# Full two-layer trunk kernel: modulation, four attention branches with gated merge, and a product-key expert FFN with dense expert sweep

A Trainium2 kernel in Tile, reviewed for correctness before it was run.

## The reference

~~~python
import math
import numpy as np
import jax
import jax.numpy as jnp
from jax import lax
D_MODEL = 1024
BATCH = 1
SEQ = 256
DEPTH = 2
GRID_W = 64
CTX_LEN = 256
Q_BLOCK = 128
EPS = 1e-6
ROPE_BASE = 10000.0
N_MOD = 6
N_BRANCHES = 4
BRANCH_WIDTH = 256
MLA_HEADS = 4
MLA_Q_RANK = 256
MLA_KV_RANK = 128
MLA_NOPE = 64
MLA_ROPE = 32
MLA_V = 64
NA_HEADS = 4
NA_HEAD_DIM = 64
NA_WIN_ROWS = 8
NA_WIN_COLS = 16
DIFF_HEADS = 4
DIFF_HALF = 32
DIFF_V = 2 * DIFF_HALF
GQA_Q_HEADS = 4
GQA_KV_HEADS = 2
GQA_HEAD_DIM = 64
PEER_HEADS = 8
PEER_NKEYS = 128
PEER_EXPERTS = PEER_NKEYS * PEER_NKEYS
PEER_QDIM = 256
PEER_TOPK = 16
PEER_CHUNK = 128
IN_SIZES = (
    MLA_Q_RANK, MLA_KV_RANK, MLA_ROPE,
    NA_HEADS * NA_HEAD_DIM, NA_HEADS * NA_HEAD_DIM, NA_HEADS * NA_HEAD_DIM,
    DIFF_HEADS * 2 * DIFF_HALF, DIFF_HEADS * 2 * DIFF_HALF, DIFF_HEADS * DIFF_V,
    GQA_Q_HEADS * GQA_HEAD_DIM, GQA_KV_HEADS * GQA_HEAD_DIM, GQA_KV_HEADS * GQA_HEAD_DIM,
)
IN_COLS = sum(IN_SIZES)
kernel_name = 'hybrid_latent_peer_trunk'
def rmsnorm(x, g):
    x32 = x.astype(jnp.float32)
    y = x32 * lax.rsqrt(jnp.mean(x32 * x32, axis=-1, keepdims=True) + EPS)
    return (y * g.astype(jnp.float32)).astype(x.dtype)
def modulate(x, shift, scale):
    return x * (1 + scale) + shift
def split_heads(t, n_heads):
    b, l, _ = t.shape
    return t.reshape(b, l, n_heads, -1).transpose(0, 2, 1, 3)
def merge_heads(t):
    b, h, l, d = t.shape
    return t.transpose(0, 2, 1, 3).reshape(b, l, h * d)
def split_cols(p):
    return jnp.split(p, np.cumsum(IN_SIZES)[:-1].tolist(), axis=-1)
def rope_1d(t, pos):
    d = t.shape[-1]
    inv_freq = jnp.power(ROPE_BASE, -jnp.arange(0, d, 2, dtype=jnp.float32) / d)
    ang = pos[:, None] * inv_freq[None, :]
    cos = jnp.cos(ang).astype(t.dtype)
    sin = jnp.sin(ang).astype(t.dtype)
    t1, t2 = t[..., : d // 2], t[..., d // 2:]
    return jnp.concatenate([t1 * cos - t2 * sin, t1 * sin + t2 * cos], axis=-1)
def axial_rope(t, rows, cols):
    h = t.shape[-1] // 2
    return jnp.concatenate([rope_1d(t[..., :h], rows), rope_1d(t[..., h:], cols)], axis=-1)
def sweep_query_blocks(f, *qs):
    l = qs[0].shape[-2]
    nb = l // Q_BLOCK
    def to_blocks(a):
        a = a.reshape(a.shape[:-2] + (nb, Q_BLOCK, a.shape[-1]))
        return jnp.moveaxis(a, -3, 0)
    out = lax.map(lambda blk: f(*blk), tuple(to_blocks(a) for a in qs))
    out = jnp.moveaxis(out, 0, -3)
    return out.reshape(out.shape[:-3] + (l, out.shape[-1]))
def attend(q, k, v, scale):
    s = jnp.einsum('bkgqd,bksd->bkgqs', q, k).astype(jnp.float32) * scale
    p = jax.nn.softmax(s, axis=-1).astype(v.dtype)
    return jnp.einsum('bkgqs,bksd->bkgqd', p, v)
def attend_latent_and_context(q_lat, k_lat, v_lat, q_ctx, k_ctx, v_ctx, scale):
    k_all = jnp.concatenate([k_lat, k_ctx], axis=2)
    v_all = jnp.concatenate([v_lat, v_ctx], axis=2)
    o_lat = sweep_query_blocks(lambda qb: attend(qb, k_all, v_all, scale), q_lat)
    o_ctx = None if q_ctx is None else attend(q_ctx, k_ctx, v_ctx, scale)
    return o_lat, o_ctx
def mla_mixer(pl, pc, rows, cols, q_norm, kv_norm, w_uq, w_ukv, with_ctx):
    def queries(q_c, rotate):
        q = split_heads(rmsnorm(q_c, q_norm) @ w_uq, MLA_HEADS)
        q_rope = q[..., MLA_NOPE:]
        if rotate:
            q_rope = axial_rope(q_rope, rows, cols)
        return jnp.concatenate([q[..., :MLA_NOPE], q_rope], axis=-1)[:, :, None]
    def keys_values(kv_c, k_r, rotate):
        kv = split_heads(rmsnorm(kv_c, kv_norm) @ w_ukv, MLA_HEADS)
        k_nope, v = kv[..., :MLA_NOPE], kv[..., MLA_NOPE:]
        k_rope = k_r[:, None]
        if rotate:
            k_rope = axial_rope(k_rope, rows, cols)
        k_rope = jnp.broadcast_to(k_rope, k_nope.shape[:-1] + (MLA_ROPE,))
        return jnp.concatenate([k_nope, k_rope], axis=-1), v
    q_lat = queries(pl[0], True)
    k_lat, v_lat = keys_values(pl[1], pl[2], True)
    k_ctx, v_ctx = keys_values(pc[1], pc[2], False)
    q_ctx = queries(pc[0], False) if with_ctx else None
    scale = (MLA_NOPE + MLA_ROPE) ** -0.5
    o_lat, o_ctx = attend_latent_and_context(q_lat, k_lat, v_lat, q_ctx, k_ctx, v_ctx, scale)
    o_ctx = merge_heads(o_ctx[:, :, 0]) if with_ctx else None
    return merge_heads(o_lat[:, :, 0]), o_ctx
def na_mixer(pl, pc, rpb, with_ctx):
    q, k, v = [split_heads(t, NA_HEADS) for t in pl]
    k_ctx, v_ctx = split_heads(pc[1], NA_HEADS), split_heads(pc[2], NA_HEADS)
    b, h, l, d = q.shape
    n_rows = l // GRID_W
    kr = min(NA_WIN_ROWS, n_rows)
    nc = NA_WIN_COLS
    scale = d ** -0.5
    q_g = q.reshape(b, h, n_rows, GRID_W, d)
    k_g = k.reshape(b, h, n_rows, GRID_W, d)
    v_g = v.reshape(b, h, n_rows, GRID_W, d)
    col_q = np.arange(GRID_W)
    col_start = np.clip(col_q - nc // 2, 0, GRID_W - nc)
    col_idx = col_start[:, None] + np.arange(nc)[None, :]
    col_off = col_idx - col_q[:, None] + (NA_WIN_COLS - 1)
    def row_block(args):
        r, q_r = args
        rs = jnp.clip(r - kr // 2, 0, n_rows - kr)
        k_rows = lax.dynamic_slice_in_dim(k_g, rs, kr, axis=2)
        v_rows = lax.dynamic_slice_in_dim(v_g, rs, kr, axis=2)
        k_win = k_rows[:, :, :, col_idx]
        v_win = v_rows[:, :, :, col_idx]
        row_off = rs + jnp.arange(kr) - r + (NA_WIN_ROWS - 1)
        bias = rpb[:, row_off[None, :, None], col_off[:, None, :]]
        s_loc = jnp.einsum('bhcd,bhicjd->bhcij', q_r, k_win).astype(jnp.float32) * scale
        s_loc = s_loc + bias.astype(jnp.float32)
        s_ctx = jnp.einsum('bhcd,bhsd->bhcs', q_r, k_ctx).astype(jnp.float32) * scale
        s = jnp.concatenate([s_loc.reshape(b, h, GRID_W, kr * nc), s_ctx], axis=-1)
        p = jax.nn.softmax(s, axis=-1).astype(v.dtype)
        p_loc = p[..., : kr * nc].reshape(b, h, GRID_W, kr, nc)
        p_ctx = p[..., kr * nc:]
        return (jnp.einsum('bhcij,bhicjd->bhcd', p_loc, v_win)
                + jnp.einsum('bhcs,bhsd->bhcd', p_ctx, v_ctx))
    o = lax.map(row_block, (jnp.arange(n_rows), jnp.moveaxis(q_g, 2, 0)))
    o_lat = merge_heads(jnp.moveaxis(o, 0, 2).reshape(b, h, l, d))
    o_ctx = None
    if with_ctx:
        q_ctx = split_heads(pc[0], NA_HEADS)[:, :, None]
        o_ctx = merge_heads(attend(q_ctx, k_ctx, v_ctx, scale)[:, :, 0])
    return o_lat, o_ctx
def diff_attend(q1, q2, k1, k2, v, lam, scale):
    s1 = jnp.einsum('bhqd,bhsd->bhqs', q1, k1).astype(jnp.float32) * scale
    s2 = jnp.einsum('bhqd,bhsd->bhqs', q2, k2).astype(jnp.float32) * scale
    p = jax.nn.softmax(s1, axis=-1) - lam * jax.nn.softmax(s2, axis=-1)
    return jnp.einsum('bhqs,bhsd->bhqd', p.astype(v.dtype), v)
def diff_mixer(pl, pc, rows, cols, lq1, lk1, lq2, lk2, subln, lam_init, with_ctx):
    q, k, v = [split_heads(t, DIFF_HEADS) for t in pl]
    q1 = axial_rope(q[..., :DIFF_HALF], rows, cols)
    q2 = axial_rope(q[..., DIFF_HALF:], rows, cols)
    k1 = axial_rope(k[..., :DIFF_HALF], rows, cols)
    k2 = axial_rope(k[..., DIFF_HALF:], rows, cols)
    kc = split_heads(pc[1], DIFF_HEADS)
    vc = split_heads(pc[2], DIFF_HEADS)
    kc1, kc2 = kc[..., :DIFF_HALF], kc[..., DIFF_HALF:]
    f32 = jnp.float32
    lam = (jnp.exp(jnp.sum(lq1.astype(f32) * lk1.astype(f32)))
           - jnp.exp(jnp.sum(lq2.astype(f32) * lk2.astype(f32))) + lam_init)
    scale = DIFF_HALF ** -0.5
    k1_all = jnp.concatenate([k1, kc1], axis=2)
    k2_all = jnp.concatenate([k2, kc2], axis=2)
    v_all = jnp.concatenate([v, vc], axis=2)
    o_lat = sweep_query_blocks(
        lambda a, b_: diff_attend(a, b_, k1_all, k2_all, v_all, lam, scale), q1, q2)
    def finish(o):
        return merge_heads(rmsnorm(o, subln) * (1 - lam_init))
    o_ctx = None
    if with_ctx:
        qc = split_heads(pc[0], DIFF_HEADS)
        o_ctx = finish(diff_attend(qc[..., :DIFF_HALF], qc[..., DIFF_HALF:], kc1, kc2, vc, lam, scale))
    return finish(o_lat), o_ctx
def gqa_mixer(pl, pc, rows, cols, q_norm, k_norm, with_ctx):
    group = GQA_Q_HEADS // GQA_KV_HEADS
    def group_q(q):
        b, h, l, d = q.shape
        return q.reshape(b, GQA_KV_HEADS, group, l, d)
    def ungroup(o):
        b, hk, g, l, d = o.shape
        return merge_heads(o.reshape(b, hk * g, l, d))
    q = axial_rope(rmsnorm(split_heads(pl[0], GQA_Q_HEADS), q_norm), rows, cols)
    k = axial_rope(rmsnorm(split_heads(pl[1], GQA_KV_HEADS), k_norm), rows, cols)
    v = split_heads(pl[2], GQA_KV_HEADS)
    k_ctx = rmsnorm(split_heads(pc[1], GQA_KV_HEADS), k_norm)
    v_ctx = split_heads(pc[2], GQA_KV_HEADS)
    q_ctx = group_q(rmsnorm(split_heads(pc[0], GQA_Q_HEADS), q_norm)) if with_ctx else None
    o_lat, o_ctx = attend_latent_and_context(group_q(q), k, v, q_ctx, k_ctx, v_ctx,
                                             GQA_HEAD_DIM ** -0.5)
    return ungroup(o_lat), (ungroup(o_ctx) if with_ctx else None)
def merge_branches(h, outs, w_branch, w_gate, b_gate, w_out):
    terms = [jax.nn.sigmoid(h @ w_gate[i] + b_gate[i]) * (o @ w_branch[i]) for i, o in enumerate(outs)]
    merged = terms[0]
    for t in terms[1:]:
        merged = merged + t
    return merged @ w_out
def peer_ffn(h, w_q, subkeys, u, v):
    b, l, d = h.shape
    tokens = h.reshape(-1, PEER_CHUNK, d)
    kk = PEER_TOPK
    def chunk(x_t):
        t = x_t.shape[0]
        q = (x_t @ w_q).reshape(t, PEER_HEADS, 2, PEER_QDIM // 2)
        s = jnp.einsum('thpd,hpnd->thpn', q, subkeys).astype(jnp.float32)
        s_top, i_top = lax.top_k(s, kk)
        cand = (s_top[:, :, 0, :, None] + s_top[:, :, 1, None, :]).reshape(t, PEER_HEADS, kk * kk)
        cand_idx = (i_top[:, :, 0, :, None] * PEER_NKEYS
                    + i_top[:, :, 1, None, :]).reshape(t, PEER_HEADS, kk * kk)
        best, pos = lax.top_k(cand, kk)
        experts = jnp.take_along_axis(cand_idx, pos, axis=-1)
        g = jax.nn.softmax(best, axis=-1).astype(x_t.dtype)
        u_sel = jnp.take(u, experts, axis=0)
        v_sel = jnp.take(v, experts, axis=0)
        a = jax.nn.gelu(jnp.einsum('td,thkd->thk', x_t, u_sel), approximate=False)
        return jnp.einsum('thk,thkd->td', g * a, v_sel)
    return lax.map(chunk, tokens).reshape(b, l, d)
def setup_inputs(seed: int = 0) -> dict:
    key = jax.random.key(seed)
    ks = iter(jax.random.split(key, 40))
    D = D_MODEL
    def nrm(shape, scale):
        return jax.random.normal(next(ks), shape, jnp.float32) * scale
    def gain(shape):
        return 1.0 + nrm(shape, 0.02)
    return {
        'x': nrm((BATCH, SEQ, D), 1.0),
        'c': nrm((BATCH, D), 1.0),
        'ctx': nrm((BATCH, CTX_LEN, D), 1.0),
        'c_ctx': nrm((D,), 1.0),
        'w_mod': nrm((DEPTH, D, N_MOD * D), 0.5 * D ** -0.5),
        'b_mod': nrm((DEPTH, N_MOD * D), 0.02),
        'norm_mix': gain((DEPTH, D)),
        'norm_ffn': gain((DEPTH, D)),
        'w_in': nrm((DEPTH, D, IN_COLS), D ** -0.5),
        'mla_q_norm': gain((DEPTH, MLA_Q_RANK)),
        'mla_kv_norm': gain((DEPTH, MLA_KV_RANK)),
        'mla_w_uq': nrm((DEPTH, MLA_Q_RANK, MLA_HEADS * (MLA_NOPE + MLA_ROPE)), MLA_Q_RANK ** -0.5),
        'mla_w_ukv': nrm((DEPTH, MLA_KV_RANK, MLA_HEADS * (MLA_NOPE + MLA_V)), MLA_KV_RANK ** -0.5),
        'na_rpb': nrm((DEPTH, NA_HEADS, 2 * NA_WIN_ROWS - 1, 2 * NA_WIN_COLS - 1), 0.5),
        'diff_lam_q1': nrm((DEPTH, DIFF_HALF), 0.1),
        'diff_lam_k1': nrm((DEPTH, DIFF_HALF), 0.1),
        'diff_lam_q2': nrm((DEPTH, DIFF_HALF), 0.1),
        'diff_lam_k2': nrm((DEPTH, DIFF_HALF), 0.1),
        'diff_subln': gain((DEPTH, DIFF_V)),
        'gqa_q_norm': gain((DEPTH, GQA_HEAD_DIM)),
        'gqa_k_norm': gain((DEPTH, GQA_HEAD_DIM)),
        'w_branch': nrm((DEPTH, N_BRANCHES, BRANCH_WIDTH, D), BRANCH_WIDTH ** -0.5),
        'w_gate': nrm((DEPTH, N_BRANCHES, D, D), D ** -0.5),
        'b_gate': nrm((DEPTH, N_BRANCHES, D), 0.02),
        'w_out': nrm((DEPTH, D, D), D ** -0.5),
        'peer_w_q': nrm((DEPTH, D, PEER_HEADS * PEER_QDIM), D ** -0.5),
        'peer_subkeys': nrm((DEPTH, PEER_HEADS, 2, PEER_NKEYS, PEER_QDIM // 2), (PEER_QDIM // 2) ** -0.5),
        'peer_u': nrm((DEPTH, PEER_EXPERTS, D), D ** -0.5),
        'peer_v': nrm((DEPTH, PEER_EXPERTS, D), 0.3),
        'final_norm': gain((D,)),
    }
def reference(x, c, ctx, c_ctx, w_mod, b_mod, norm_mix, norm_ffn, w_in,
              mla_q_norm, mla_kv_norm, mla_w_uq, mla_w_ukv, na_rpb,
              diff_lam_q1, diff_lam_k1, diff_lam_q2, diff_lam_k2, diff_subln,
              gqa_q_norm, gqa_k_norm, w_branch, w_gate, b_gate, w_out,
              peer_w_q, peer_subkeys, peer_u, peer_v, final_norm):
    l_lat = x.shape[1]
    pos = jnp.arange(l_lat)
    rows = (pos // GRID_W).astype(jnp.float32)
    cols = (pos % GRID_W).astype(jnp.float32)
    for l in range(DEPTH):
        with_ctx = l < DEPTH - 1
        mod_lat = (jax.nn.silu(c) @ w_mod[l] + b_mod[l])[:, None, :]
        mod_ctx = jax.nn.silu(c_ctx) @ w_mod[l] + b_mod[l]
        sh1, sc1, g1, sh2, sc2, g2 = jnp.split(mod_lat, N_MOD, axis=-1)
        csh1, csc1, cg1, csh2, csc2, cg2 = jnp.split(mod_ctx, N_MOD, axis=-1)
        h = modulate(rmsnorm(x, norm_mix[l]), sh1, sc1)
        hc = modulate(rmsnorm(ctx, norm_mix[l]), csh1, csc1)
        pl = split_cols(h @ w_in[l])
        pc = split_cols(hc @ w_in[l])
        outs = [
            mla_mixer(pl[0:3], pc[0:3], rows, cols, mla_q_norm[l], mla_kv_norm[l],
                      mla_w_uq[l], mla_w_ukv[l], with_ctx),
            na_mixer(pl[3:6], pc[3:6], na_rpb[l], with_ctx),
            diff_mixer(pl[6:9], pc[6:9], rows, cols, diff_lam_q1[l], diff_lam_k1[l],
                       diff_lam_q2[l], diff_lam_k2[l], diff_subln[l],
                       0.8 - 0.6 * math.exp(-0.3 * l), with_ctx),
            gqa_mixer(pl[9:12], pc[9:12], rows, cols, gqa_q_norm[l], gqa_k_norm[l], with_ctx),
        ]
        x = x + g1 * merge_branches(h, [o[0] for o in outs], w_branch[l], w_gate[l], b_gate[l], w_out[l])
        h = modulate(rmsnorm(x, norm_ffn[l]), sh2, sc2)
        x = x + g2 * peer_ffn(h, peer_w_q[l], peer_subkeys[l], peer_u[l], peer_v[l])
        if with_ctx:
            ctx = ctx + cg1 * merge_branches(hc, [o[1] for o in outs], w_branch[l], w_gate[l],
                                             b_gate[l], w_out[l])
            hc = modulate(rmsnorm(ctx, norm_ffn[l]), csh2, csc2)
            ctx = ctx + cg2 * peer_ffn(hc, peer_w_q[l], peer_subkeys[l], peer_u[l], peer_v[l])
    return rmsnorm(x, final_norm)
_drawn_inputs = setup_inputs
def setup_inputs(seed=0):
    import zlib
    import numpy as np
    out = dict(_drawn_inputs(seed))
    spreads = {}
    factors = {'norm_mix': 8.0,
     'norm_ffn': 5.199,
     'mla_q_norm': 8.0,
     'mla_kv_norm': 8.0,
     'na_rpb': 6.323,
     'diff_lam_q1': 7.227,
     'diff_lam_k1': 5.605,
     'diff_lam_q2': 4.812,
     'diff_lam_k2': 3.141,
     'diff_subln': 8.0,
     'gqa_q_norm': 8.0,
     'gqa_k_norm': 8.0,
     'b_gate': 8.0,
     'final_norm': 2.93}
    for name, (base, spread) in spreads.items():
        noise = np.random.default_rng([zlib.crc32(name.encode()), seed]).standard_normal(out[name].shape)
        drawn = base * np.exp(spread * noise) if base else spread * noise
        out[name] = jnp.asarray(drawn.astype(out[name].dtype))
    for name, factor in factors.items():
        out[name] = (out[name] * factor).astype(out[name].dtype)
    return out
~~~

## The kernel

A first version; none has passed the check yet.

The kernel runs the whole two-layer trunk on one core, keeping the latent and context tokens feature-major in a resident `X` tile. Large projections use a high/low float32r split with three products, which approaches fp32 accuracy at float32r matmul speed. Attention, norms and routing stay in fp32. The expert FFN evaluates every expert densely, builds the gate matrix from one-hot fp16 matmuls, and accumulates the value product in four PSUM banks across all 128 expert rows.

~~~python
import math
import numpy as np
import concourse.bass as bass
import concourse.tile as tile
from concourse import mybir
F32 = mybir.dt.float32
F32R = mybir.dt.float32r
F16 = mybir.dt.float16
U32 = mybir.dt.uint32
AF = mybir.ActivationFunctionType
OP = mybir.AluOpType
AX = mybir.AxisListType
PSUM = bass.MemoryType.PSUM
D = 1024
DT = 8
T = 256
DEPTH = 2
EPS = 1e-6
GRID_W = 64
NEG = -1.0e30
LAT = slice(0, 256)
CTX = slice(256, 512)
ALL = slice(0, 512)
NB = [16 // (a + 1) for a in range(16)]
OFF = [sum(NB[:a]) for a in range(17)]
NC_ = OFF[16]
TB = 8
GSCALE = 4096.0
class K:
    def __init__(self, tc, a, out):
        self.tc, self.nc, self.a, self.out = tc, tc.nc, a, out
        self.n_lo = 0
    def rsqrt(self, pool, out, ss, inv_n, tag):
        nc = self.nc
        shape = [out.shape[0]] + [int(s) for s in out.shape[1:]]
        v = pool.tile(shape, F32, name="rs_v", tag=tag + "v")
        t = pool.tile(shape, F32, name="rs_t", tag=tag + "t")
        nc.vector.tensor_scalar(v, ss, inv_n, EPS, op0=OP.mult, op1=OP.add)
        nc.scalar.activation(t, v, AF.Sqrt)
        nc.vector.reciprocal(out, t)
        nc.vector.tensor_mul(t, out, out)
        nc.vector.tensor_mul(t, t, v)
        nc.vector.tensor_scalar(t, t, -0.5, 1.5, op0=OP.mult, op1=OP.add)
        nc.vector.tensor_mul(out, out, t)
    def split(self, hi, lo, src, lo_engine=None):
        nc = self.nc
        nc.scalar.activation(hi, src, AF.Copy)
        (lo_engine or nc.vector).tensor_sub(lo, src, hi.bitcast(F32))
    def weights(self, pool, src, n, pool_share):
        nc = self.nc
        raw = pool.tile([128, n], F32, name="w_raw", tag="raw", bufs=3)
        nc.sync.dma_start(raw, src)
        hi = pool.tile([128, n], F32R, name="w_hi", tag="hi", bufs=2)
        lo = pool.tile([128, n], F32R, name="w_lo", tag="lo", bufs=2)
        self.n_lo += pool_share
        eng = nc.vector
        if self.n_lo >= 1.0:
            self.n_lo -= 1.0
            eng = nc.gpsimd
        self.split(hi, lo, raw, eng)
        return hi, lo, raw
    def mm(self, ps, hi, lo, xhi, xlo, nk, start=True, stop=True, w0=0):
        nc = self.nc
        n, i = 3 * nk, 0
        for kt in range(nk):
            w = hi[:, w0 + kt * 128:w0 + kt * 128 + 128]
            for x in (xhi, xlo):
                nc.tensor.matmul(ps, w, x(kt), start=start and i == 0, stop=False)
                i += 1
        for kt in range(nk):
            i += 1
            nc.tensor.matmul(ps, lo[:, w0 + kt * 128:w0 + kt * 128 + 128], xhi(kt), start=False,
                             stop=stop and i == n)
    def run(self):
        tc, nc, a = self.tc, self.nc, self.a
        with tc.tile_pool(name="const", bufs=1) as cp:
            self.consts(cp)
            self.X = cp.tile([128, DT, 512], F32, name="X")
            nc.sync.dma_start(self.X.rearrange("p a b -> p (a b)"), a["xT"])
            for l in range(DEPTH):
                self.mod(l, cp)
                self.mixers(l, cp)
                self.peer(l, 0, cp)
                if l < DEPTH - 1:
                    self.peer(l, 1, cp)
            self.final(cp)
    def consts(self, cp):
        nc, a = self.nc, self.a
        self.ident = cp.tile([128, 128], F32, name="ident")
        nc.sync.dma_start(self.ident, a["ident"])
        self.ones = cp.tile([128, 128], F32, name="ones")
        nc.vector.memset(self.ones, 1.0)
        self.cv = cp.tile([128, DT, 32], F32, name="cv")
        nc.vector.memset(self.cv, 0.0)
        craw = cp.tile([128, DT, 2], F32, name="craw")
        nc.sync.dma_start(craw.rearrange("p a b -> p (a b)"), a["cT"])
        nc.scalar.activation(self.cv[:, :, 0:2], craw, AF.Silu)
        self.modT = cp.tile([128, 48, 2], F32, name="modT")
        self.gsc = cp.tile([128, 2, DT, 2], F32, name="gsc")
        self.small = cp.tile([128, 48 + 16 + 32], F32, name="small")
    def mod(self, l, cp):
        tc, nc, a = self.tc, self.nc, self.a
        nc.sync.dma_start(self.small, a["small"][l])
        with (
            tc.tile_pool(name="modw", bufs=1) as wp,
            tc.tile_pool(name="modp", bufs=1, space=PSUM) as pp,
        ):
            for q in range(12):
                ps = pp.tile([128, 128], F32, name="mps", tag="mps", bufs=2)
                raws = []
                for g in range(4):
                    raw = wp.tile([128, 1024], F32, name="mraw", tag="mraw", bufs=12)
                    nc.sync.dma_start(raw, a["w_mod"][l, q * 4 + g])
                    raws.append(raw)
                for kt in range(DT):
                    for g in range(4):
                        nc.tensor.matmul(ps[g * 32:g * 32 + 32, :], self.cv[:, kt, :],
                                         raws[g][:, kt * 128:kt * 128 + 128],
                                         start=kt == 0, stop=kt == DT - 1, skip_group_check=True)
                rows = wp.tile([128, 128], F32, name="mrows", tag="mrows", bufs=2)
                nc.vector.tensor_copy(rows, ps)
                pt = pp.tile([128, 128], F32, name="mpt", tag="mpt", bufs=2)
                nc.tensor.transpose(pt, rows, self.ident)
                nc.vector.tensor_add(
                    self.modT[:, q * 4:q * 4 + 4, :],
                    pt.rearrange("p (g r) -> p g r", r=32)[:, :, 0:2],
                    self.small[:, q * 4:q * 4 + 4, None].to_broadcast([128, 4, 2]))
            for j, m in ((0, 1), (1, 4)):
                nc.vector.scalar_tensor_tensor(
                    self.gsc[:, j], self.modT[:, m * 8:m * 8 + 8, :], 1.0,
                    self.small[:, 48 + j * 8:56 + j * 8, None].to_broadcast([128, DT, 2]),
                    op0=OP.add, op1=OP.mult)
    def norm_mod(self, wk, psum, hi, lo, cols, j, m_shift, ps_tag):
        nc = self.nc
        n = cols.stop - cols.start
        ps = psum.tile([128, 512], F32, name="nps", tag=ps_tag)
        for dt in range(DT):
            sq = wk.tile([128, n], F32, name="nsq", tag="nsq", bufs=2)
            nc.scalar.activation(sq, self.X[:, dt, cols], AF.Square)
            nc.tensor.matmul(ps[:, :n], self.ones, sq, start=dt == 0, stop=dt == DT - 1)
        r = wk.tile([128, n], F32, name="nr", tag="nr")
        self.rsqrt(wk, r, ps[:, :n], 1.0 / D, "nrs")
        for dt in range(DT):
            h = wk.tile([128, n], F32, name="nh", tag="nsq", bufs=2)
            for s in range(2):
                c0, c1 = max(cols.start, s * T), min(cols.stop, s * T + T)
                if c0 >= c1:
                    continue
                hv = h[:, c0 - cols.start:c1 - cols.start]
                nc.vector.scalar_tensor_tensor(
                    hv, self.X[:, dt, c0:c1], self.gsc[:, j, dt, s:s + 1],
                    r[:, c0 - cols.start:c1 - cols.start], op0=OP.mult, op1=OP.mult)
                nc.scalar.activation(hv, hv, AF.Identity,
                                     bias=self.modT[:, m_shift * 8 + dt, s:s + 1])
            self.split(hi[:, dt, :], lo[:, dt, :], h)
    def mixers(self, l, cp):
        tc = self.tc
        with (
            tc.tile_pool(name="mixw", bufs=1) as wp,
            tc.tile_pool(name="mixh", bufs=1) as hp,
        ):
            hhi = hp.tile([128, DT, 512], F32R, name="hhi")
            hlo = hp.tile([128, DT, 512], F32R, name="hlo")
            othi = hp.tile([128, 8, 512], F32R, name="othi")
            otlo = hp.tile([128, 8, 512], F32R, name="otlo")
            with tc.tile_pool(name="mixa", bufs=1) as ap:
                P = self.project(l, wp, ap, hhi, hlo)
                self.attention(l, ap, P, othi, otlo)
            self.merge(l, wp, hhi, hlo, othi, otlo)
    def project(self, l, wp, ap, hhi, hlo):
        tc, nc, a = self.tc, self.nc, self.a
        last = l == DEPTH - 1
        P = {}
        with (
            tc.tile_pool(name="prj", bufs=1) as wk,
            tc.tile_pool(name="prjp", bufs=2, space=PSUM) as pp,
        ):
            self.norm_mod(wk, pp, hhi, hlo, ALL, 0, 0, "acc")
            cs = wk.tile([128, 4, 256], F32, name="cs")
            nc.sync.dma_start(cs.rearrange("p a b -> p (a b)"), a["rope"])
            rm = wk.tile([128, 3, 128], F32, name="rm")
            nc.sync.dma_start(rm.rearrange("p a b -> p (a b)"), a["rotm"])
            wu = wk.tile([128, 2 * 384 + 512], F32, name="wu")
            nc.sync.dma_start(wu, a["w_mla"][l])
            gains = wk.tile([128, 5], F32, name="gains")
            nc.sync.dma_start(gains, a["gains"][l])
            def xh(h, c):
                return lambda kt: h[:, kt, c]
            def proj(m, c):
                hi, lo, _ = self.weights(wp, a["w_in"][l, m], 1024, 0.4)
                ps = pp.tile([128, 512], F32, name="acc", tag="acc")
                n = c.stop - c.start
                self.mm(ps[:, :n], hi, lo, xh(hhi, c), xh(hlo, c), DT)
                return ps[:, :n]
            def rope(t, k):
                ps = pp.tile([128, 512], F32, name="aux", tag="aux")
                nc.tensor.matmul(ps[:, :T], rm[:, k, :], t[:, LAT], start=True, stop=True)
                u = wk.tile([128, T], F32, name="ru", tag="ru", bufs=2)
                nc.vector.tensor_mul(u, ps[:, :T], cs[:, 2 * k + 1, :])
                nc.vector.tensor_mul(t[:, LAT], t[:, LAT], cs[:, 2 * k, :])
                nc.vector.tensor_add(t[:, LAT], t[:, LAT], u)
            def headnorm(ts, gs, mat, inv_n):
                n = ts[0].shape[1]
                ps = pp.tile([128, 512], F32, name="aux", tag="aux")
                for i, t in enumerate(ts):
                    sq = wk.tile([128, n], F32, name="hsq", tag="nsq", bufs=2)
                    nc.scalar.activation(sq, t, AF.Square)
                    nc.tensor.matmul(ps[:, :n], mat, sq, start=i == 0, stop=i == len(ts) - 1)
                r = wk.tile([128, n], F32, name="hr", tag="nr")
                self.rsqrt(wk, r, ps[:, :n], inv_n, "nrs")
                for t, g in zip(ts, gs):
                    nc.vector.scalar_tensor_tensor(t, t, g, r, op0=OP.mult, op1=OP.mult)
            qc = LAT if last else ALL
            qn = qc.stop
            spec = [("ql", 2, qc), ("kvl", 1, ALL), ("kr", 1, ALL), ("naq", 2, qc), ("nak", 2, ALL),
                    ("dq", 2, qc), ("dk", 2, ALL), ("gq", 2, qc), ("gk", 1, ALL)]
            m = 0
            for name, cnt, c in spec:
                for i in range(cnt):
                    ps = proj(m, c)
                    m += 1
                    pool = wk if name in ("ql", "kvl") else ap
                    t = pool.tile([128, c.stop], F32, name=f"{name}{i}")
                    nc.scalar.activation(t, ps, AF.Copy, scale=0.125 if name == "naq" else 1.0)
                    P[name, i] = t
            V = ap.tile([128, 4, 640 + 256], F32, name="V")
            for i in range(5):
                ps = proj(m, ALL)
                m += 1
                t = wk.tile([128, 512], F32, name="vT", tag="vT", bufs=2)
                nc.vector.tensor_copy(t, ps)
                pt = pp.tile([128, 512], F32, name="aux", tag="aux")
                for k in range(4):
                    nc.tensor.transpose(pt[:, k * 128:k * 128 + 128], t[:, k * 128:k * 128 + 128],
                                        self.ident)
                nc.scalar.activation(V[:, :, i * 128:i * 128 + 128],
                                     pt.rearrange("p (k c) -> p k c", k=4), AF.Copy)
            P["V"] = V
            headnorm([P["ql", 0], P["ql", 1]], [gains[:, 0:1], gains[:, 1:2]], self.ones, 1.0 / 256)
            headnorm([P["kvl", 0]], [gains[:, 2:3]], self.ones, 1.0 / 128)
            for nm, g in ((("gq", 0), 3), (("gq", 1), 3), (("gk", 0), 4)):
                headnorm([P[nm]], [gains[:, g:g + 1]], rm[:, 2, :], 1.0 / 64)
            for i in range(3):
                ps = pp.tile([128, 512], F32, name="acc", tag="acc")
                for kt in range(2):
                    nc.tensor.matmul(ps[:, :qn], wu[:, kt * 384 + i * 128:kt * 384 + i * 128 + 128],
                                     P["ql", kt], start=kt == 0, stop=kt == 1)
                t = ap.tile([128, qn], F32, name=f"mq{i}")
                nc.scalar.activation(t, ps[:, :qn], AF.Copy)
                P["mq", i] = t
            for i in range(2):
                ps = pp.tile([128, 512], F32, name="acc", tag="acc")
                nc.tensor.matmul(ps, wu[:, 768 + i * 128:768 + i * 128 + 128], P["kvl", 0],
                                 start=True, stop=True)
                t = ap.tile([128, 512], F32, name=f"mk{i}")
                nc.scalar.activation(t, ps, AF.Copy)
                P["mk", i] = t
            for k in range(4):
                ps = pp.tile([128, 512], F32, name="acc", tag="acc")
                nc.tensor.matmul(ps[:, :256], P["kvl", 0][:, k * 128:k * 128 + 128],
                                 wu[:, 1024:1280], start=True, stop=True)
                nc.vector.tensor_copy(V[:, k, 640:896], ps[:, :256])
            rope(P["mq", 2], 0)
            rope(P["kr", 0], 0)
            for nm in (("dq", 0), ("dq", 1), ("dk", 0), ("dk", 1)):
                rope(P[nm], 0)
            for nm in (("gq", 0), ("gq", 1), ("gk", 0)):
                rope(P[nm], 1)
        return P
    def attention(self, l, ap, P, othi, otlo):
        tc, nc, a = self.tc, self.nc, self.a
        last = l == DEPTH - 1
        lam_init = 0.8 - 0.6 * math.exp(-0.3 * l)
        V = P["V"]
        with (
            tc.tile_pool(name="att", bufs=1) as wk,
            tc.tile_pool(name="attp", bufs=2, space=PSUM) as pp,
        ):
            bias = wk.tile([128, 2, 4, 256], F32, name="bias")
            nc.sync.dma_start(bias.rearrange("p a b c -> p (a b c)"), a["na_bias"][l])
            lv = wk.tile([128, 4, 32], F32, name="lv")
            nc.sync.dma_start(lv.rearrange("p a b -> p (a b)"),
                              a["lam"][l:l + 1].to_broadcast([128, 128]))
            sub = wk.tile([128, 64], F32, name="sub")
            nc.sync.dma_start(sub, a["subln"][l:l + 1].to_broadcast([128, 64]))
            nc.vector.tensor_scalar(sub, sub, 1.0 - lam_init, None, op0=OP.mult)
            lp = wk.tile([128, 2, 32], F32, name="lp")
            for i in range(2):
                nc.vector.tensor_mul(lp[:, i], lv[:, 2 * i], lv[:, 2 * i + 1])
            ls = wk.tile([128, 2], F32, name="ls")
            nc.vector.tensor_reduce(ls, lp, axis=AX.X, op=OP.add)
            nc.scalar.activation(ls, ls, AF.Exp)
            lam = wk.tile([128, 1], F32, name="lam")
            nc.vector.tensor_sub(lam, ls[:, 0:1], ls[:, 1:2])
            nc.vector.tensor_scalar(lam, lam, lam_init, None, op0=OP.add)
            od = wk.tile([128, 4, 256], F32, name="od")
            def softmax(s, nk, scale, su):
                mx = wk.tile([128, 1], F32, name="mx", tag="mx", bufs=4)
                nc.vector.tensor_reduce(mx, s, axis=AX.X, op=OP.max)
                nm = wk.tile([128, 1], F32, name="nm", tag="nm", bufs=4)
                nc.vector.tensor_scalar(nm, mx, -scale, None, op0=OP.mult)
                e = wk.tile([128, 512], F32, name="e", tag="e", bufs=4)
                nc.scalar.activation(e[:, :nk], s, AF.Exp, bias=nm, scale=scale, accum_out=su)
                return e
            def pv(o, e, kts, vc):
                pt = pp.tile([128, 512], F32, name="pt", tag="pt")
                n = len(kts)
                for i in range(n):
                    nc.tensor.transpose(pt[:, i * 128:i * 128 + 128], e[:, i * 128:i * 128 + 128],
                                        self.ident)
                p = wk.tile([128, 512], F32, name="p", tag="p", bufs=3)
                nc.scalar.activation(p[:, :n * 128], pt[:, :n * 128], AF.Copy)
                for i, k in enumerate(kts):
                    nc.tensor.matmul(o, p[:, i * 128:i * 128 + 128], V[:, k, vc:vc + 64],
                                     start=i == 0, stop=i == n - 1)
            def store(i, qt, osb):
                pt = pp.tile([128, 256], F32, name="ot", tag="ot")
                for k in range(2):
                    nc.tensor.transpose(pt[:, k * 128:k * 128 + 128], osb[:, k * 128:k * 128 + 128],
                                        self.ident)
                pv_ = pt.rearrange("p (k t) -> p k t", k=2)
                c = slice(qt * 128, qt * 128 + 128)
                self.split(othi[:, 2 * i:2 * i + 2, c], otlo[:, 2 * i:2 * i + 2, c], pv_)
            for qt in range(2 if last else 4):
                lat = qt < 2
                kc = ALL if lat else CTX
                kts = [0, 1, 2, 3] if lat else [2, 3]
                nk = 128 * len(kts)
                q = slice(qt * 128, qt * 128 + 128)
                for br in range(4):
                    o = pp.tile([128, 4, 64], F32, name="o", tag="ot")
                    su = wk.tile([128, 4], F32, name="su", tag="su", bufs=3)
                    for h in range(4):
                        r0 = 64 * (h % 2)
                        s = pp.tile([128, 512], F32, name="s", tag="s", bufs=4)
                        sv = s[:, :nk]
                        if br == 0:
                            nc.tensor.matmul(sv, P["mq", h // 2][r0:r0 + 64, q],
                                             P["mk", h // 2][r0:r0 + 64, kc], start=True, stop=False)
                            nc.tensor.matmul(sv, P["mq", 2][h * 32:h * 32 + 32, q],
                                             P["kr", 0][h * 32:h * 32 + 32, kc], start=False,
                                             stop=True)
                            e = softmax(sv, nk, 96.0 ** -0.5, su[:, h:h + 1])
                            pv(o[:, h], e, kts, 640 + h * 64)
                        elif br == 1:
                            nc.tensor.matmul(sv, P["naq", h // 2][r0:r0 + 64, q],
                                             P["nak", h // 2][r0:r0 + 64, kc], start=True, stop=True)
                            if lat:
                                nc.vector.tensor_add(s[:, :256], s[:, :256], bias[:, qt, h, :])
                            e = softmax(sv, nk, 1.0, su[:, h:h + 1])
                            pv(o[:, h], e, kts, h * 64)
                        elif br == 2:
                            es, rs = [], []
                            for z in range(2):
                                if z:
                                    s = pp.tile([128, 512], F32, name="s", tag="s", bufs=4)
                                    sv = s[:, :nk]
                                rr = slice(r0 + 32 * z, r0 + 32 * z + 32)
                                nc.tensor.matmul(sv, P["dq", h // 2][rr, q], P["dk", h // 2][rr, kc],
                                                 start=True, stop=True)
                                u = wk.tile([128, 1], F32, name="u", tag="u", bufs=4)
                                es.append(softmax(sv, nk, 32.0 ** -0.5, u))
                                v = wk.tile([128, 1], F32, name="v", tag="v", bufs=4)
                                nc.vector.reciprocal(v, u)
                                rs.append(v)
                            nc.vector.tensor_scalar(es[1][:, :nk], es[1][:, :nk], rs[1], lam,
                                                    op0=OP.mult, op1=OP.mult)
                            nc.vector.scalar_tensor_tensor(es[0][:, :nk], es[0][:, :nk], rs[0],
                                                           es[1][:, :nk], op0=OP.mult,
                                                           op1=OP.subtract)
                            pv(o[:, h], es[0], kts, 256 + h * 64)
                        else:
                            kv = h // 2
                            rr = slice(64 * kv, 64 * kv + 64)
                            nc.tensor.matmul(sv, P["gq", h % 2][rr, q], P["gk", 0][rr, kc],
                                             start=True, stop=True)
                            e = softmax(sv, nk, 0.125, su[:, h:h + 1])
                            pv(o[:, h], e, kts, 512 + kv * 64)
                    if br == 2:
                        nc.vector.tensor_copy(od[:, qt].rearrange("p (h c) -> p h c", h=4), o)
                        continue
                    rc = wk.tile([128, 4], F32, name="rc", tag="rc", bufs=3)
                    nc.vector.reciprocal(rc, su)
                    osb = wk.tile([128, 256], F32, name="osb", tag="osb", bufs=2)
                    nc.vector.tensor_mul(osb.rearrange("p (h c) -> p h c", h=4), o,
                                         rc[:, :, None].to_broadcast([128, 4, 64]))
                    store(br, qt, osb)
            nq = 2 if last else 4
            odv = od[:, :nq].rearrange("p q (h c) -> p (q h) c", h=4)
            sq = wk.tile([128, nq * 4, 64], F32, name="osq")
            nc.vector.tensor_mul(sq, odv, odv)
            ss = wk.tile([128, nq * 4], F32, name="oss")
            nc.vector.tensor_reduce(ss, sq, axis=AX.X, op=OP.add)
            r = wk.tile([128, nq * 4], F32, name="or")
            self.rsqrt(wk, r, ss, 1.0 / 64, "ors")
            nc.vector.tensor_mul(odv, odv, r[:, :, None].to_broadcast([128, nq * 4, 64]))
            nc.vector.tensor_mul(odv, odv, sub[:, None, :].to_broadcast([128, nq * 4, 64]))
            for qt in range(nq):
                store(2, qt, od[:, qt])
    def merge(self, l, wp, hhi, hlo, othi, otlo):
        tc, nc, a = self.tc, self.nc, self.a
        c = LAT if l == DEPTH - 1 else ALL
        n = c.stop
        with (
            tc.tile_pool(name="mrg", bufs=1) as wk,
            tc.tile_pool(name="mrgp", bufs=2, space=PSUM) as pp,
        ):
            mhi = wk.tile([128, DT, n], F32R, name="mhi")
            mlo = wk.tile([128, DT, n], F32R, name="mlo")
            for dt in range(DT):
                mg = wk.tile([128, n], F32, name="mg", tag="mg", bufs=2)
                for i in range(4):
                    hi, lo, _ = self.weights(wp, a["w_gb"][l, i * 8 + dt], 1280, 0.4)
                    g = pp.tile([128, 512], F32, name="g", tag="g")[:, :n]
                    self.mm(g, hi, lo, lambda kt: hhi[:, kt, c], lambda kt: hlo[:, kt, c], DT)
                    sg = wk.tile([128, n], F32, name="sg", tag="sg", bufs=2)
                    nc.scalar.activation(sg, g, AF.Sigmoid,
                                         bias=self.small[:, 64 + i * 8 + dt:65 + i * 8 + dt])
                    b = pp.tile([128, 512], F32, name="b", tag="b")[:, :n]
                    self.mm(b, hi, lo, lambda kt: othi[:, 2 * i + kt, c],
                            lambda kt: otlo[:, 2 * i + kt, c], 2, w0=1024)
                    if i == 0:
                        nc.vector.tensor_mul(mg, b, sg)
                    else:
                        nc.vector.tensor_mul(sg, b, sg)
                        nc.vector.tensor_add(mg, mg, sg)
                self.split(mhi[:, dt, :], mlo[:, dt, :], mg)
            for dt in range(DT):
                hi, lo, _ = self.weights(wp, a["w_out"][l, dt], 1024, 0.4)
                o = pp.tile([128, 512], F32, name="g", tag="g")[:, :n]
                self.mm(o, hi, lo, lambda kt: mhi[:, kt, :], lambda kt: mlo[:, kt, :], DT)
                for s in range(n // T):
                    cc = slice(s * T, s * T + T)
                    nc.vector.scalar_tensor_tensor(
                        self.X[:, dt, cc], o[:, cc], self.modT[:, 2 * 8 + dt, s:s + 1],
                        self.X[:, dt, cc], op0=OP.mult, op1=OP.add)
    def peer(self, l, s, cp):
        tc, nc, a = self.tc, self.nc, self.a
        c = slice(s * T, s * T + T)
        with (
            tc.tile_pool(name="prw", bufs=1) as wp,
            tc.tile_pool(name="prh", bufs=1) as hp,
            tc.tile_pool(name="prp", bufs=2, space=PSUM) as pp,
        ):
            hhi = hp.tile([128, DT, T], F32R, name="phhi")
            hlo = hp.tile([128, DT, T], F32R, name="phlo")
            i1T = hp.tile([128, T], F16, name="i1T")
            i2T = hp.tile([128, T], F16, name="i2T")
            gA = hp.tile([128, T], F16, name="gA")
            gB = hp.tile([128, T], F16, name="gB")
            park = [hp.tile([128, 64, T], F32, name="park0"), None]
            iotaT = hp.tile([128, 128, TB], F16, name="iotaT")
            nc.sync.dma_start(iotaT.rearrange("p a b -> p (a b)"), a["iotaT"])
            vacc = [pp.tile([128, 2, T], F32, name=f"vacc{i}", bufs=1) for i in range(4)]
            def u_step(half, j):
                hi, lo, _ = self.weights(wp, a["u"][l, half * 64 + j], 1024, 0.6)
                ps = pp.tile([128, 512], F32, name="acc", tag="acc")[:, :T]
                self.mm(ps, hi, lo, lambda kt: hhi[:, kt, :], lambda kt: hlo[:, kt, :], DT)
                nc.scalar.activation(park[half][:, j, :], ps, AF.Gelu)
            def g_step(half, t0):
                w0 = half * 64
                tt = slice(t0, t0 + TB)
                p2 = hp.tile([128, 128, TB], F16, name="p2", tag="p2", bufs=1)
                nc.vector.tensor_tensor(p2, iotaT, i2T[:, None, tt].to_broadcast([128, 128, TB]),
                                        op=OP.is_equal)
                p1 = hp.tile([128, 64, TB], F16, name="p1", tag="p1", bufs=1)
                nc.vector.tensor_tensor(p1, iotaT[:, w0:w0 + 64, :],
                                        i1T[:, None, tt].to_broadcast([128, 64, TB]),
                                        op=OP.is_equal)
                pa = hp.tile([128, 64, TB], F16, name="pa", tag="pa", bufs=1)
                pb = hp.tile([128, 64, TB], F16, name="pb", tag="pb", bufs=1)
                nc.vector.tensor_mul(pa, p1, gA[:, None, tt].to_broadcast([128, 64, TB]))
                nc.vector.tensor_mul(pb, p1, gB[:, None, tt].to_broadcast([128, 64, TB]))
                for b in range(TB // 8):
                    ps = pp.tile([128, 8, 64], F32, name="gps", tag="gps")
                    for t in range(8):
                        k = b * 8 + t
                        nc.tensor.matmul(ps[:, t, :], p2[:, :, k], pa[:, :, k], start=True,
                                         stop=False)
                        nc.tensor.matmul(ps[:, t, :], p2[:, :, k], pb[:, :, k], start=False,
                                         stop=True)
                    w = park[half][:, :, t0 + b * 8:t0 + b * 8 + 8].rearrange("p j t -> p t j")
                    nc.vector.scalar_tensor_tensor(w, ps, 1.0 / GSCALE, w, op0=OP.mult,
                                                   op1=OP.mult)
            def v_step(half, j):
                hi, lo, _ = self.weights(wp, a["v"][l, half * 64 + j], 1024, 0.6)
                whi = hp.tile([128, T], F32R, name="whi", tag="whi", bufs=2)
                wlo = hp.tile([128, T], F32R, name="wlo", tag="wlo", bufs=2)
                self.split(whi, wlo, park[half][:, j, :])
                first, end = half == 0 and j == 0, half == 1 and j == 63
                for dt in range(DT):
                    o = vacc[dt // 2][:, dt % 2, :]
                    w = slice(dt * 128, dt * 128 + 128)
                    nc.tensor.matmul(o, hi[:, w], whi, start=first and dt % 2 == 0, stop=False,
                                     skip_group_check=True)
                    nc.tensor.matmul(o, hi[:, w], wlo, start=False, stop=False,
                                     skip_group_check=True)
                for dt in range(DT):
                    o = vacc[dt // 2][:, dt % 2, :]
                    w = slice(dt * 128, dt * 128 + 128)
                    nc.tensor.matmul(o, lo[:, w], whi, start=False, stop=end and dt % 2 == 1,
                                     skip_group_check=True)
            with tc.tile_pool(name="prk", bufs=1) as wk:
                self.route(l, s, c, wp, wk, pp, hhi, hlo, i1T, i2T, gA, gB)
            for j in range(64):
                u_step(0, j)
            with tc.tile_pool(name="prk1", bufs=1) as kp:
                park[1] = kp.tile([128, 64, T], F32, name="park1")
                ng = T // TB
                for j in range(64):
                    u_step(1, j)
                    if j % (64 // ng) == 64 // ng - 1:
                        g_step(0, j // (64 // ng) * TB)
                for j in range(64):
                    v_step(0, j)
                    if j % (64 // ng) == 64 // ng - 1:
                        g_step(1, j // (64 // ng) * TB)
                for j in range(64):
                    v_step(1, j)
                for dt in range(DT):
                    nc.vector.scalar_tensor_tensor(
                        self.X[:, dt, c], vacc[dt // 2][:, dt % 2, :],
                        self.modT[:, 5 * 8 + dt, s:s + 1], self.X[:, dt, c], op0=OP.mult,
                        op1=OP.add)
    def route(self, l, s, c, wp, wk, pp, hhi, hlo, i1T, i2T, gA, gB):
        nc, a = self.nc, self.a
        self.norm_mod(wk, pp, hhi, hlo, c, 1, 3, "acc")
        val = [wk.tile([128, 16, 16], F32, name=f"val{i}") for i in range(2)]
        idx = [wk.tile([128, 16, 16], U32, name=f"idx{i}") for i in range(2)]
        for m in range(16):
            hi, lo, _ = self.weights(wp, a["w_q"][l, m], 1024, 0.4)
            sk = wk.tile([128, 128], F32, name="sk", tag="sk", bufs=2)
            nc.sync.dma_start(sk, a["subk"][l, m])
            ps = pp.tile([128, 512], F32, name="acc", tag="acc")[:, :T]
            self.mm(ps, hi, lo, lambda kt: hhi[:, kt, :], lambda kt: hlo[:, kt, :], DT)
            q = wk.tile([128, T], F32, name="q", tag="q", bufs=2)
            nc.scalar.activation(q, ps, AF.Copy)
            sp = pp.tile([128, 512], F32, name="gps", tag="gps")[:, :T]
            for t in range(2):
                nc.tensor.matmul(sp[:, t * 128:t * 128 + 128], q[:, t * 128:t * 128 + 128], sk,
                                 start=True, stop=True)
            sc = wk.tile([128, T], F32, name="sc", tag="sc", bufs=2)
            nc.scalar.activation(sc, sp, AF.Copy)
            for t in range(2):
                sv = sc[:, t * 128:t * 128 + 128]
                self.top16(wk, sv, val[t][:, m, :], idx[t][:, m, :], 128)
        idxf = wk.tile([128, 16, 16], F32, name="idxf", bufs=2)
        for t in range(2):
            v = val[t].rearrange("p (h z) k -> p h z k", z=2)
            nc.vector.tensor_copy(idxf, idx[t])
            x = idxf.rearrange("p (h z) k -> p h z k", z=2)
            cand = wk.tile([128, 8, NC_], F32, name="cand", tag="cand")
            ce = wk.tile([128, 8, NC_], F32, name="ce", tag="ce")
            for A in range(9):
                if A < 8:
                    n, o = NB[A], OFF[A]
                    v1 = v[:, :, 0, A:A + 1].to_broadcast([128, 8, n])
                    x1 = x[:, :, 0, A:A + 1].to_broadcast([128, 8, n])
                    v2, x2 = v[:, :, 1, :n], x[:, :, 1, :n]
                else:
                    n, o = 8, OFF[8]
                    v1, x1 = v[:, :, 0, 8:16], x[:, :, 0, 8:16]
                    v2 = v[:, :, 1, 0:1].to_broadcast([128, 8, n])
                    x2 = x[:, :, 1, 0:1].to_broadcast([128, 8, n])
                nc.vector.tensor_add(cand[:, :, o:o + n], v1, v2)
                nc.vector.scalar_tensor_tensor(ce[:, :, o:o + n], x1, 128.0, x2, op0=OP.mult,
                                               op1=OP.add)
            best = wk.tile([128, 8, 16], F32, name="best", tag="best")
            pos = wk.tile([128, 8, 16], U32, name="pos", tag="pos")
            for h in range(8):
                self.top16(wk, cand[:, h, :], best[:, h, :], pos[:, h, :], NC_)
            g = wk.tile([128, 8, 16], F32, name="g", tag="g")
            nc.vector.tensor_sub(g, best, best[:, :, 0:1].to_broadcast([128, 8, 16]))
            nc.scalar.activation(g, g, AF.Exp)
            gs = wk.tile([128, 8], F32, name="gs", tag="gs")
            nc.vector.tensor_reduce(gs, g, axis=AX.X, op=OP.add)
            nc.vector.reciprocal(gs, gs)
            nc.vector.tensor_mul(g, g, gs[:, :, None].to_broadcast([128, 8, 16]))
            posf = wk.tile([128, 8, 16], F32, name="posf", tag="posf")
            nc.vector.tensor_copy(posf, pos)
            ef = wk.tile([128, 8, 16], F32, name="ef", tag="ef")
            for h in range(8):
                oh = wk.tile([128, 16, NC_], F32, name="oh", tag="oh")
                nc.vector.tensor_tensor(oh, posf[:, h, :, None].to_broadcast([128, 16, NC_]),
                                        self.iota50(wk)[:, None, :].to_broadcast([128, 16, NC_]),
                                        op=OP.is_equal)
                nc.vector.tensor_mul(oh, oh, ce[:, h, None, :].to_broadcast([128, 16, NC_]))
                nc.vector.tensor_reduce(ef[:, h, :], oh, axis=AX.X, op=OP.add)
            ei = wk.tile([128, 128], U32, name="ei", tag="ei")
            e2 = wk.tile([128, 2, 128], U32, name="e2", tag="e2")
            nc.vector.tensor_copy(ei, ef.rearrange("p h k -> p (h k)"))
            nc.vector.tensor_scalar(e2[:, 0], ei, 7, None, op0=OP.logical_shift_right)
            nc.vector.tensor_scalar(e2[:, 1], ei, 127, None, op0=OP.bitwise_and)
            e2f = wk.tile([128, 2, 128], F32, name="e2f", tag="e2f")
            nc.vector.tensor_copy(e2f, e2)
            ps = pp.tile([128, 512], F32, name="gps", tag="gps")
            nc.tensor.transpose(ps[:, 0:128], e2f[:, 0], self.ident)
            nc.tensor.transpose(ps[:, 128:256], e2f[:, 1], self.ident)
            nc.tensor.transpose(ps[:, 256:384], g.rearrange("p h k -> p (h k)"), self.ident)
            tt = slice(t * 128, t * 128 + 128)
            nc.vector.tensor_copy(i1T[:, tt], ps[:, 0:128])
            nc.vector.tensor_copy(i2T[:, tt], ps[:, 128:256])
            gT = wk.tile([128, 128], F32, name="gT", tag="gT")
            nc.vector.tensor_scalar(gT, ps[:, 256:384], GSCALE, None, op0=OP.mult)
            nc.vector.tensor_copy(gA[:, tt], gT)
            nc.vector.tensor_sub(gB[:, tt], gT, gA[:, tt])
    def iota50(self, wk):
        if getattr(self, "_i50", None) is None or self._i50[0] is not wk:
            t = wk.tile([128, NC_], F32, name="i50")
            self.nc.gpsimd.iota(t, pattern=[[1, NC_]], base=0, channel_multiplier=0,
                                allow_small_or_imprecise_dtypes=True)
            self._i50 = (wk, t)
        return self._i50[1]
    def top16(self, wk, src, val, idx, n):
        nc = self.nc
        nc.vector.max(val[:, 0:8], src)
        nc.vector.max_index(idx[:, 0:8], val[:, 0:8], src)
        rest = wk.tile([128, n], F32, name="rest", tag=f"rest{n}", bufs=2)
        nc.vector.match_replace(rest, val[:, 0:8], src, -3.0e38)
        nc.vector.max(val[:, 8:16], rest)
        nc.vector.max_index(idx[:, 8:16], val[:, 8:16], rest)
    def final(self, cp):
        tc, nc, a = self.tc, self.nc, self.a
        with (
            tc.tile_pool(name="fin", bufs=1) as wk,
            tc.tile_pool(name="finp", bufs=1, space=PSUM) as pp,
        ):
            fn = wk.tile([128, DT], F32, name="fn")
            nc.sync.dma_start(fn, a["fnorm"])
            ps = pp.tile([128, T], F32, name="fps")
            for dt in range(DT):
                sq = wk.tile([128, T], F32, name="fsq", bufs=2)
                nc.scalar.activation(sq, self.X[:, dt, LAT], AF.Square)
                nc.tensor.matmul(ps, self.ones, sq, start=dt == 0, stop=dt == DT - 1)
            r = wk.tile([128, T], F32, name="fr")
            self.rsqrt(wk, r, ps, 1.0 / D, "frs")
            y = wk.tile([128, DT, T], F32, name="y")
            for dt in range(DT):
                nc.vector.scalar_tensor_tensor(y[:, dt], self.X[:, dt, LAT], fn[:, dt:dt + 1], r,
                                               op0=OP.mult, op1=OP.mult)
            nc.sync.dma_start(self.out, y.rearrange("p a b -> p (a b)"))
def _tiles(w):
    k, m = w.shape
    return np.ascontiguousarray(
        w.reshape(k // 128, 128, m // 128, 128).transpose(2, 1, 0, 3)).reshape(m // 128, 128, k)
def _cols():
    sizes = [256, 128, 32, 256, 256, 256, 256, 256, 256, 256, 128, 128]
    at = np.concatenate([[0], np.cumsum(sizes)])
    seg = [np.arange(at[i], at[i + 1]) for i in range(12)]
    gq = np.concatenate([seg[9][h * 64:h * 64 + 64] for h in (0, 2, 1, 3)])
    order = [seg[0], seg[1], np.tile(seg[2], 4), seg[3], seg[4], seg[6], seg[7], gq, seg[10],
             seg[5], seg[8], seg[11]]
    return np.concatenate(order)
def _rope_tables():
    pos = np.arange(T)
    rows = (pos // GRID_W).astype(np.float32)
    cols = (pos % GRID_W).astype(np.float32)
    out = np.zeros((128, 4, T), np.float32)
    rot = np.zeros((128, 3, 128), np.float32)
    for k, n in ((0, 32), (1, 64)):
        half = n // 2
        q = half // 2
        inv = np.power(np.float32(10000.0),
                       -np.arange(0, half, 2, dtype=np.float32) / np.float32(half))
        for p in range(128):
            i = p % n
            pp = rows if i < half else cols
            j = i % half
            ang = (pp * inv[j % q]).astype(np.float32)
            out[p, 2 * k] = np.cos(ang)
            out[p, 2 * k + 1] = np.sin(ang)
            if j < q:
                rot[p + q, k, p] = -1.0
            else:
                rot[p - q, k, p] = 1.0
    for p in range(128):
        rot[p, 2, p // 64 * 64:p // 64 * 64 + 64] = 1.0
    return out.reshape(128, -1), rot.reshape(128, -1)
def _na_bias(rpb):
    r, c = np.arange(T) // GRID_W, np.arange(T) % GRID_W
    start = np.clip(c - 8, 0, GRID_W - 16)
    ro = r[None, :] - r[:, None] + 7
    co = c[None, :] - c[:, None] + 15
    ok = (c[None, :] >= start[:, None]) & (c[None, :] < start[:, None] + 16)
    b = rpb[:, ro, np.clip(co, 0, 30)]
    b = np.where(ok[None], b, np.float32(NEG)).astype(rpb.dtype)
    return np.ascontiguousarray(b.reshape(4, 2, 128, T).transpose(2, 1, 0, 3)).reshape(128, -1)
def _cold(v):
    return v.reshape(-1, 128).T
def prepare(i):
    i = {k: np.asarray(v) for k, v in i.items()}
    L = range(DEPTH)
    a = {}
    x = np.concatenate([i["x"][0], i["ctx"][0]], 0)
    a["xT"] = x.T.reshape(DT, 128, 512).transpose(1, 0, 2).reshape(128, -1)
    cc = np.stack([i["c"][0], i["c_ctx"]], 1)
    a["cT"] = cc.reshape(DT, 128, 2).transpose(1, 0, 2).reshape(128, -1)
    a["ident"] = np.eye(128, dtype=np.float32)
    a["iotaT"] = np.tile(np.repeat(np.arange(128), TB)[None], (128, 1)).astype(np.float16)
    a["rope"], a["rotm"] = _rope_tables()
    a["w_mod"] = np.stack([_tiles(i["w_mod"][l]) for l in L])
    a["small"] = np.stack([np.concatenate([
        _cold(i["b_mod"][l]), _cold(i["norm_mix"][l]), _cold(i["norm_ffn"][l]),
        _cold(i["b_gate"][l].reshape(-1))], 1) for l in L])
    cols = _cols()
    a["w_in"] = np.stack([_tiles(i["w_in"][l][:, cols]) for l in L])
    hd = np.arange(384).reshape(4, 96)
    uq = np.concatenate([hd[:, :64].reshape(-1), hd[:, 64:].reshape(-1)])
    kv = np.arange(512).reshape(4, 128)
    ukv = np.concatenate([kv[:, :64].reshape(-1), kv[:, 64:].reshape(-1)])
    a["w_mla"] = np.stack([np.concatenate([
        i["mla_w_uq"][l][:, uq].reshape(2, 128, 384).transpose(1, 0, 2).reshape(128, 768),
        i["mla_w_ukv"][l][:, ukv]], 1) for l in L])
    a["gains"] = np.stack([np.stack([
        i["mla_q_norm"][l][:128], i["mla_q_norm"][l][128:], i["mla_kv_norm"][l],
        np.tile(i["gqa_q_norm"][l], 2), np.tile(i["gqa_k_norm"][l], 2)], 1) for l in L])
    a["na_bias"] = np.stack([_na_bias(i["na_rpb"][l]) for l in L])
    a["lam"] = np.stack([np.concatenate([
        i["diff_lam_q1"][l], i["diff_lam_k1"][l], i["diff_lam_q2"][l], i["diff_lam_k2"][l]])
        for l in L])
    a["subln"] = i["diff_subln"]
    a["w_gb"] = np.stack([np.concatenate([np.concatenate([
        _tiles(i["w_gate"][l, b]), _tiles(i["w_branch"][l, b])], 2) for b in range(4)]) for l in L])
    a["w_out"] = np.stack([_tiles(i["w_out"][l]) for l in L])
    a["w_q"] = np.stack([_tiles(i["peer_w_q"][l]) for l in L])
    a["subk"] = i["peer_subkeys"].reshape(DEPTH, 16, 128, 128).transpose(0, 1, 3, 2)
    a["u"] = i["peer_u"].reshape(DEPTH, 128, 128, DT, 128).transpose(0, 1, 4, 3, 2).reshape(
        DEPTH, 128, 128, 1024)
    a["v"] = i["peer_v"].reshape(DEPTH, 128, 128, 1024)
    a["fnorm"] = _cold(i["final_norm"])
    return {k: np.ascontiguousarray(v) for k, v in a.items()}
def build(arrays):
    import concourse.bacc as bacc
    nc = bacc.Bacc("TRN2", target_bir_lowering=False, num_devices=1)
    aps = {k: nc.dram_tensor(f"in_{k}", v.shape, mybir.dt.from_np(v.dtype),
                             kind="ExternalInput").ap() for k, v in arrays.items()}
    out = nc.dram_tensor("out_y", (128, DT * T), F32, kind="ExternalOutput").ap()
    with tile.TileContext(nc) as tc:
        K(tc, aps, out).run()
    return nc
def kernel(**inputs):
    from concourse.bass_utils import run_bass_kernel_spmd as run
    arrays = prepare(inputs)
    nc = build(arrays)
    r = run(nc, [{f"in_{k}": v for k, v in arrays.items()}], core_ids=[0])
    y = np.asarray(r.results[0]["out_y"])
    return np.ascontiguousarray(y.reshape(128, DT, T).transpose(2, 1, 0).reshape(1, T, D))
~~~

## The check

The check is the build for the chip, then a run in the instruction-level simulator with its race detector on. The run must end, and the outputs must be finite and agree with the reference within bounds. The ways it can end:

A. it passes
B. a data race: two accesses to the same memory (SBUF, PSUM or DRAM) that nothing orders, a PSUM bank conflict among them
C. a semaphore race: a wait that different increments can meet, or an increment or clear that is not ordered with a wait and can change what the wait sees
D. deadlock or hang: instructions wait on each other for ever, whether the build finds the cycle, the simulator stops, or the run times out
E. NaN or inf turns up in an output or on the way
F. wrong values: finite, but they differ from the reference by more than the check allows
G. a read of memory that was never written or still holds another tile's data, or an access out of bounds
H. the build refuses the kernel: no space, an operand or instruction that the hardware rules do not allow, or a check of the builder such as low-precision accumulation
I. the chip stops the program with an error

## The review, before the run

**SBUF space.** The expert phase is tightest.
- Constants take 19,392 B per partition, `prw` 28,672, `prh` 95,232 and `park1` 65,536.
- The total is 208,832 B, against about 212,992 usable by the Trainium skill's SBUF page. It fits with about 4 KB spare.
- Projection comes to about 203 KB and attention to about 205 KB. Both fit.

**PSUM space.** Attention uses `pt` 2, `ot` 2 and `s` 4, which is eight banks. The expert phase uses `acc` 2, `gps` 2 and four `vacc`, also eight. The other phases use four or fewer.

**Accumulation bits.**
- `vacc` holds two `dt` halves per bank, with `start=first and dt % 2 == 0`. The even half clears the bank and the odd half's first matmul then overwrites. The even half is not restarted later, so no partial sum is lost.
- In `mod`, four accumulations are interleaved in one bank at `ps[g * 32:g * 32 + 32, :]`. The Trainium skill's PSUM page says a start clears bits per bank and quadrant, so these groups are independent.
- `pv` and `g_step` finish each group before the next start in the bank.

**Engine conflicts on a bank.** `split` on PSUM reads the bank on ScalarE, then on VectorE. The subtraction needs `hi`, so the two reads are ordered. In softmax, `Exp` needs `nm`, which follows the max.

**Slots and stale reads.**
- The `ot` tag is shared by `o` and the store's transpose over two slots. Each `o` is released by its own evacuation, so there is no cycle.
- `e` has four slots and branch 2 holds two at once.
- `i50` is rebuilt for each routing pool.
- For branch 2, `su` is allocated and never touched, which is harmless.

**Layouts.**
- `_cols` gives 15 query/key tiles plus 5 value tiles, in the order `spec` consumes them.
- The grouped query order (0, 2, 1, 3) matches `P["gq", h % 2][rr, q]`.
- The rotation matrix gives -t2 and +t1 as the reference does.
- The neighbourhood bias covers all four rows, since the window clips to four.
- Modulation offsets 0 to 5 and the gate bias at column 64 agree with `small`.
- `u` is contracted over features and `v` over the second key index, both consistent with `park[half][:, j, :]`.

**Routing.**
- The candidate set (A+1)(B+1) ≤ 16 has 50 entries, and `OFF[8]` is 42, so the last block fills 42 to 49.
- Expert ids stay below 16,384, exact in fp32. Indices up to 127 are exact in fp16.
- Gates are scaled by 4096 and split into `gA` and `gB`, so they keep about 22 bits.
- `g_step` covers t0 = 0 to 248 in each half.

**Uninitialised data.** `cv` is cleared before the two live columns are filled. In the last layer only latent columns of `othi` and `od` are written and read.

**Numerics.** Attention logits have spreads near 50 to 64, so softmax is sharp. The three-term split leaves about 2^-24 relative error, so logit errors stay small. A near-tie swap at the sixteenth expert moves only a small gate weight. The mask of -1e30 and the fill of -3e38 are finite, and no row is fully masked.

**Least trusted place.** Small matmul tiles at partition 96 carry no explicit tile position:
- `P["mq", 2][h * 32:h * 32 + 32, q]` with h = 3
- `slice(r0 + 32 * z, ...)` at 96
- `ps[96:128]` in `mod`

The Trainium skill's TensorE page lists 0/32/64/96 as tile positions, so the array supports it. A builder that declines to infer 96 would refuse the kernel.

A second doubt is the latent score of branch 0. At h = 1 it accumulates a 64-row tile at 64, then a 32-row tile at 32, into one bank with nothing but PE order between them. The tile sizes differ and PE order is kept, so this is probably accepted.

The remaining risk is builder rules on float32r outputs from GpSimd.

Chances: A 0.45, B 0.09, C 0.01, D 0.04, E 0.02, F 0.09, G 0.04, H 0.25, I 0.01.

Forecast: A

## The result

The version passed the check.

## Why

No earlier try and no run with a part left out is shown, so the pass confirms the outcome. The reasons below are read from the code.

**Shared accumulator banks.** Each `vacc` bank holds two `dt` halves, and `start=first and dt % 2 == 0` starts only the even one. That start clears the written-bits of the whole bank, so the odd half's first matmul overwrites even though it has no start. With `start=first` alone, the odd start would clear the even half's bits. The later `lo[:, w]` product would then replace the even sum instead of adding to it.

**Small groups in one bank.** In `g_step` the `pa` and `pb` products of one token are adjacent, with `start=True` and then `start=False`. Had all eight `pa` products come first, the last start would have cleared the bits of the other seven. Their `pb` products would then have overwritten. In `pv` one head's group ends before the next head starts in the same `o` bank. In `mod` the four groups are interleaved, but `ps[g * 32:g * 32 + 32, :]` puts each in its own quadrant.

**Bank conflicts.** `split` reads a PSUM source on ScalarE and then on VectorE. The subtraction takes `hi` as an input, which orders the two. Only `weights` passes `nc.gpsimd`, and there `raw`, `hi` and `lo` are all in SBUF. Handing GpSimd the `pv_` split in `store` would have been illegal, since GpSimd cannot reach PSUM.

**VectorE operands.** Every VectorE instruction has at most one PSUM tensor input, for example `tensor_mul(mg, b, sg)`. The partition slices occur only in matmul operands and outputs, so no VectorE instruction has inputs that start in different quadrants.

**Matmul partitions.** `np.tile(seg[2], 4)` repeats the shared rope key at 0, 32, 64 and 96. So `P["mq", 2][h * 32:h * 32 + 32, q]` and `P["kr", 0][h * 32:h * 32 + 32, kc]` start at the same partition. The query head order `(0, 2, 1, 3)` does the same for the grouped branch. The builder accepted the tiles at 96.

**Order of the expert phases.** With `TB = 8`, `ng` is 32, and a `g_step` runs at every odd `j` with `t0` from 0 to 248. All of `g_step(0, …)` precedes `v_step(0, 0)`, and all of `g_step(1, …)` precedes `v_step(1, 0)`. Moving the second set into the `v_step(1, j)` loop would have let early rows use ungated activations.

**Space.** The expert phase needs 19,392 + 28,672 + 95,232 + 65,536 = 208,832 B of about 212,992 B. The routing pool `prk` closes before `park1` opens. At 65,536 B, `park1` would not have fitted beside it. PSUM uses all eight banks there and in attention.

**Cached iota.** `self._i50[0] is not wk` rebuilds the tile for each routing pool. Without that test, later calls would read a tile of a closed pool.

**Numerics.** Expert ids stay below 16,384 and are exact in fp32. Indices up to 127 are exact in fp16. `gA` and `gB` carry two fp16 pieces of each gate. One Newton step refines the reciprocal of the tabulated square root.

**Not settled.** Nothing shown gives the width of float32r, the size of the error, the margin to the bounds, or how many routing choices differed from the reference. Which of these details are strictly needed is not run.

## On a chip

The pass leaves branch 0 of the attention open. For `h` = 1 and `h` = 2 the 64-row product and the 32-row rope product use disjoint row groups (64–127 then 32–63, and 0–63 then 64–95) and write one PSUM bank back to back. The PSUM page cited in the review reports a collision error for concurrent writes from different row tiles of one tiling mode; these differ in tile size, so that measurement does not cover them. The same page also quotes AWS that different row tiles cannot access one bank at the same time and that software must keep them apart, without limiting this to one tile size. Whether the two products overlap in time here is not run on a chip.

## The review in hindsight

The forecast was right. What decided it was working the two tight resources in numbers, 208,832 B of SBUF and eight PSUM banks, and following the written-bits through `start=first and dt % 2 == 0`. The place it trusted least, the tiles at partition 96, was accepted, as the tile positions it cited suggested.

Three points are weaker.
- "The three-term split leaves about 2^-24 relative error" has no source. No page or line shown gives the width of float32r, so the conclusion about the logits was assumed.
- For branch 0 it named only `h = 1`. `h = 2` also places its two products in disjoint row groups. "Probably accepted" treated this as a builder question, whereas the open part is what the chip does.
- It left two rules unclosed that the code closes quickly: at most one PSUM input per VectorE instruction, and both SBUF inputs starting in the same quadrant.

The builder doubts it named beside the 0.25, the tiles at 96 and float32r outputs from GpSimd, are supported by no page or line shown.

## What to carry to other kernels

Where several accumulation groups share a PSUM bank, list the order of the matmuls and check that no start comes while another group in the same quadrants is still open. A start clears the bits of the whole bank there, not only of its own columns. For a large fused kernel, add up SBUF bytes and PSUM banks for the worst phase, and check which pools close before the largest one opens. When small tiles of different row groups and different tile sizes write one bank in the same quadrants, do not take a simulator pass as clearing them: the PSUM page quotes AWS that different row tiles cannot access one bank at the same time and that software must keep them apart, without limiting this to one tile size, so check whether the writes can overlap or go to different banks.
